# A change to a kernel

A Trainium2 kernel in raw Bass. Each change is traced through the code before it is run; then its result is given, and at the end why.

## The inputs

From the reference program:

~~~python
D_MODEL = 1024
BATCH = 1
SEQ = 1024
DEPTH = 2
DEC_BATCH = 8
DEC_SEQ = 16
PAST_LEN = 256
CHUNK = 64
Q_BLOCK = 128
HEAD_DIM = 64
FOX_HEADS = 4
FOX_DIM = FOX_HEADS * HEAD_DIM
FORGET_BIAS_INIT = 3.0
MLA_HEADS = 8
MLA_NOPE = 64
MLA_ROPE = 32
MLA_V = 64
MLA_Q_RANK = 256
MLA_KV_RANK = 128
MLA_DIM = MLA_HEADS * MLA_V
ROPE_THETA = 10000.0
SWA_HEADS = 4
SWA_KV_HEADS = 2
SWA_DIM = SWA_HEADS * HEAD_DIM
WINDOW = 128
WINDOW_CHUNKS = WINDOW // CHUNK
REL_BUCKETS = 32
REL_MAX_DIST = 128
D_MIX = FOX_DIM + MLA_DIM + SWA_DIM
D_FF = 4 * D_MODEL
SPLIT_SIZES = (FOX_DIM, FOX_DIM, FOX_DIM, FOX_HEADS,
               MLA_Q_RANK, MLA_KV_RANK, MLA_ROPE,
               SWA_DIM, SWA_KV_HEADS * HEAD_DIM, SWA_KV_HEADS * HEAD_DIM)
D_IN = sum(SPLIT_SIZES)
NEG_INF = -1e30
EPS = 1e-6
kernel_name = 'hybrid_fox_mla_swa_stream_step'
_drawn_inputs = setup_inputs
def setup_inputs(seed: int = 0) -> dict:
    key = jax.random.key(seed)
    ks = jax.random.split(key, 23)
    nrm = lambda k, shape, scale=1.0: scale * jax.random.normal(k, shape, jnp.float32)
    swa_len = min(WINDOW, PAST_LEN)
    return {
        'x_prompt': nrm(ks[0], (BATCH, SEQ, D_MODEL)),
        'x_sample': nrm(ks[1], (DEC_BATCH, DEC_SEQ, D_MODEL)),
        'cache_fox_k': nrm(ks[2], (DEPTH, DEC_BATCH, PAST_LEN, FOX_HEADS, HEAD_DIM)),
        'cache_fox_v': nrm(ks[3], (DEPTH, DEC_BATCH, PAST_LEN, FOX_HEADS, HEAD_DIM)),
        'cache_fox_logf': jax.nn.log_sigmoid(FORGET_BIAS_INIT + nrm(ks[4], (DEPTH, DEC_BATCH, PAST_LEN, FOX_HEADS))),
        'cache_mla_ckv': nrm(ks[5], (DEPTH, DEC_BATCH, PAST_LEN, MLA_KV_RANK)),
        'cache_mla_krope': nrm(ks[6], (DEPTH, DEC_BATCH, PAST_LEN, MLA_ROPE)),
        'cache_swa_k': nrm(ks[7], (DEPTH, DEC_BATCH, swa_len, SWA_KV_HEADS, HEAD_DIM)),
        'cache_swa_v': nrm(ks[8], (DEPTH, DEC_BATCH, swa_len, SWA_KV_HEADS, HEAD_DIM)),
        'w_in': nrm(ks[9], (DEPTH, D_MODEL, D_IN), D_MODEL ** -0.5),
        'b_forget': FORGET_BIAS_INIT + nrm(ks[10], (DEPTH, FOX_HEADS), 0.5),
        'g_q_a': 1.0 + nrm(ks[11], (DEPTH, MLA_Q_RANK), 0.05),
        'w_uq': nrm(ks[12], (DEPTH, MLA_Q_RANK, MLA_HEADS * (MLA_NOPE + MLA_ROPE)), MLA_Q_RANK ** -0.5),
        'g_kv_a': 1.0 + nrm(ks[13], (DEPTH, MLA_KV_RANK), 0.05),
        'w_ukv': nrm(ks[14], (DEPTH, MLA_KV_RANK, MLA_HEADS * (MLA_NOPE + MLA_V)), MLA_KV_RANK ** -0.5),
        'swa_sinks': nrm(ks[15], (DEPTH, SWA_HEADS), 0.5),
        'w_out': nrm(ks[16], (DEPTH, D_MIX, D_MODEL), D_MIX ** -0.5),
        'g_attn': 1.0 + nrm(ks[17], (DEPTH, D_MODEL), 0.05),
        'g_mlp': 1.0 + nrm(ks[18], (DEPTH, D_MODEL), 0.05),
        'w_up': nrm(ks[19], (DEPTH, D_MODEL, D_FF), D_MODEL ** -0.5),
        'w_down': nrm(ks[20], (DEPTH, D_FF, D_MODEL), D_FF ** -0.5),
        'rel_bias': nrm(ks[21], (REL_BUCKETS, SWA_HEADS), 0.5),
        'g_final': 1.0 + nrm(ks[22], (D_MODEL,), 0.05),
    }
def setup_inputs(seed=0):
    import zlib
    import numpy as np
    out = dict(_drawn_inputs(seed))
    spreads = {}
    factors = {'g_q_a': 8.0, 'swa_sinks': 38.98}
    for name, (base, spread) in spreads.items():
        noise = np.random.default_rng([zlib.crc32(name.encode()), seed]).standard_normal(out[name].shape)
        drawn = base * np.exp(spread * noise) if base else spread * noise
        out[name] = __import__('jax').numpy.asarray(drawn.astype(out[name].dtype))
    for name, factor in factors.items():
        out[name] = (out[name] * factor).astype(out[name].dtype)
    return out
~~~

## The kernel

This version passes the check below. Parts that the changes do not touch are left out, as marked.

~~~python
from contextlib import ExitStack
import concourse.bass as bass
from concourse import mybir
ALU = mybir.AluOpType
ACT = mybir.ActivationFunctionType
AX_X = mybir.AxisListType.X
F32 = mybir.dt.float32
F32R = mybir.dt.float32r
BF16 = mybir.dt.bfloat16
P = 128
D = 1024
DEPTH = 2
NPT = 8
NT = NPT + 1
TOK = NT * P
KC = D // P
STREAMS, NEW = 8, 16
HD = 64
FOX_H, MLA_H, SWA_H = 4, 8, 4
ROPE, QR, KVR = 32, 256, 128
QK_M = HD + ROPE
FF = 4 * D
NEG = -1e30
EPS = 1e-6
SLABS_IN = [(0, 512), (512, 260), (772, 416), (1188, 512)]
D_IN = 1700
FSLAB = 512
NSLAB = FF // FSLAB
# ... lines 29 to 31 left out
PC_OUT = 8
# ... lines 33 to 65 stand in the diff
    def __init__(self, sem, per_layer, before=0):
        self.sem, self.per_layer, self.before = sem, per_layer, before
    def at(self, layer, k):
        return layer * self.per_layer + (k + self.before)
class Chain:
    def __init__(self, eng, steps, layer):
        self.eng, self.steps, self.layer, self.k = eng, steps, layer, 0
    def link(self, ins):
        self.k += 1
        ins.then_inc(self.steps.sem, 1)
        self.eng.wait_ge(self.steps.sem, self.steps.at(self.layer, self.k))
    def close(self):
        assert self.k == self.steps.per_layer, (self.steps.sem, self.k)
def hybrid_step(nc, a, c, o):
    (y_p, y_s, fk_p, fv_p, lf_p, ckv_p, kr_p, sk_p, sv_p, fk_s, fv_s, lf_s, ckv_s, kr_s, sk_s, sv_s) = o
    with ExitStack() as ctx:
        first = 16512
        def at(name, offset, shape, dt=F32):
            return nc.alloc_sbuf_tensor_at(name, shape, dt, offset=first + offset)
        RING = 0
        RAW = RING + NSLOT * 8192
        HT = RAW + 2 * 4096
        Z = HT + 2 * KC * TOK * 4
# ... lines 89 to 96 left out
        def keep(name, shape, dt=F32):
            n = 2 if dt == BF16 else 4
            for s in shape[1:]:
                n *= s
            t = at(name, top[0], shape, dt)
            top[0] += (n + 31) // 32 * 32
            assert top[0] <= END, (top[0], END)
            return t
        identF = keep("identF", [P, P])
        identB = keep("identB", [P, P], BF16)
        cmaskB = keep("cmaskB", [P, P], BF16)
        mmaskB = keep("mmaskB", [P, P], BF16)
# ... lines 109 to 112 left out
        mhalf = keep("mhalf", [P, 2 * NT])
        one = keep("one", [P, 1])
        epsc = keep("epsc", [P, 2 * NT])
# ... lines 116 to 126 stand in the diff
        logf = keep("logf", [P, NT, FOX_H])
        NRM = Z + 41472
        LATT = NRM + 20480
        qkTf = at("qkTf", Z, [P, 4, TOK])
        Vf = at("Vf", Z + 18432, [P, NT, 256])
        qkTs = at("qkTs", Z + 27648, [P, 3, TOK])
# ... lines 133 to 148 left out
        kTm = at("kTm", HT, [QK_M, MLA_H, NPT * P])
        Vm = at("Vm", HT + 32768, [P, NPT, 512])
        nb8 = at("nb8", HT + 49152, [P, FOX_H, NPT * P])
        bias8 = at("bias8", HT + 65536, [P, SWA_H, 256])
        cs = at("cs", HT + 69632, [P, NT, 2, 16])
        kpeTs = at("kpeTs", HT + 70784, [P, P])
        pbuf = [at(f"pbuf{i}", RING + i * 4096, [P, NPT * P]) for i in range(3)]
        lb = [at(f"lb{i}", RING + i * 2048, [P, FOX_H, P]) for i in range(2)]
        krt = at("krt", RING + 8192, [P, 2, NT, 16])
        ptb = [at(f"ptb{i}", RING + 12288 + i * 2048, [P, 512]) for i in range(2)]
# ... lines 159 to 161 left out
        qTm = [at(f"qTm{i}", RING + 24576 + i * 4096, [QK_M, MLA_H, P]) for i in range(2)]
        omix = [at(f"omix{i}", RING + 32768 + i * 4096, [P, D]) for i in range(2)]
# ... lines 164 to 190 left out
        ps = ctx.enter_context(nc.psum_tensor("ps", [P, 8 * 512], F32))
        def bank(i, n=1):
            return ps[:, i * 512:(i + n) * 512]
# ... lines 194 to 204 left out
        xs_d = nc.dram_tensor("residual_scratch", [NT, P, D], F32).ap()
# ... lines 206 to 209 left out
        def signal(name, per_layer, before=0):
            return Signal(ctx.enter_context(nc.semaphore(name)), per_layer, before)
# ... lines 212 to 248 left out
        sc_mm = signal("scores_ready", len(UNITS))
        sm_done = signal("probs_ready", len(UNITS))
        max_done = signal("max_done", NATTN)
# ... lines 252 to 258 stand in the diff
        mix_out = [signal(f"mix_out{i}", 16 * NPT // 2) for i in range(2)]
# ... lines 260 to 270 left out
        sexp = signal("stream_probs_ready", NI)
        snorm = signal("stream_probs_normalised", NI)
        spt = signal("stream_probs_transposed", NI)
        spt_ev = signal("stream_probsT_copied", NI)
        spv = signal("stream_values_product", NI)
        acc_ev = signal("stream_out_copied", 3)
# ... lines 277 to 283 stand in the diff
        m_lo = signal("mixT_lo", NT)
        out_mm = signal("out_product", 18)
# ... lines 286 to 298 stand in the diff
        dve_chain = signal("dve_chain", DVE_CHAIN)
        pool_chain = signal("pool_chain", POOL_CHAIN)
        toks = [slice(t * P, (t + 1) * P) for t in range(NT)]
        def in_piece(l, s, j):
            c0, w = SLABS_IN[s]
# ... lines 304 to 331 left out
        def _(sp):
            def load(dst, src, sem):
                sp.dma_start(dst, src).then_inc(sem.sem, 16)
# ... lines 335 to 353 left out
            with sp.Fori(0, DEPTH) as l:
# ... lines 355 to 388 left out
                sp.wait_ge(z_ev.sem, z_ev.at(l, 36))
# ... lines 390 to 393 left out
                sp.wait_ge(kr_ok.sem, kr_ok.at(l, 1))
                load(kr_p[l, 0].rearrange("(t p) d -> p t d", p=P), zc[:, 0:NPT, 384:416], prep_out)
                load(kr_s[l].rearrange("s q d -> (s q) d"), zc[:, NPT, 384:416], prep_out)
                sp.wait_ge(lat_ok.sem, lat_ok.at(l, NT))
                load(ckv_p[l, 0].rearrange("(t p) d -> p t d", p=P), zc[:, 0:NPT, 256:384], prep_out)
                load(ckv_s[l].rearrange("s q d -> (s q) d"), zc[:, NPT, 256:384], prep_out)
                sp.wait_ge(lf_ok.sem, lf_ok.at(l, 1))
                load(lf_p[l, 0].rearrange("(t p) h -> p t h", p=P), logf[:, 0:NPT, :], prep_out)
                load(lf_s[l].rearrange("s q h -> (s q) h"), logf[:, NPT, :], prep_out)
# ... lines 403 to 409 stand in the diff
                load(kr_c[:].rearrange("p s a d -> p (s a) d"),
# ... lines 411 to 423 left out
                sp.wait_ge(mixs_ok.sem, mixs_ok.at(l, 1))
                sp.wait_ge(prep_out.sem, prep_out.at(l, 16 * 10))
                for i in range(2):
                    sp.wait_ge(mix_out[i].sem, mix_out[i].at(l, 16 * NPT // 2))
                    sp.wait_ge(stg_out[i].sem, stg_out[i].at(l, stg_out[i].per_layer))
                load(mixin[0][:], mix_d[0], mixin_in[0])
                load(mixin[1][:], mix_d[1], mixin_in[1])
# ... lines 431 to 437 stand in the diff
                for t in range(2, NPT):
                    sp.wait_ge(m_tp.sem, m_tp.at(l, t - 1))
# ... lines 440 to 448 left out
                with sp.Fori(0, NSLAB - 1) as s:
# ... lines 450 to 456 stand in the diff
            yp = y_p.rearrange("b (t p) d -> (b t) p d", p=P)
            for t in range(NT):
                sp.wait_ge(fin["yF_done"].sem, t + 1)
                load(yp[t] if t < NPT else y_s.rearrange("s q d -> (s q) d"), h2buf[t % 2][:], fin[f"yF_out{t % 2}"])
            sp.wait_ge(fin["yF_out0"].sem, 16 * 5)
            sp.wait_ge(fin["yF_out1"].sem, 16 * 4)
            sp.wait_ge(prep_out.sem, prep_out.at(DEPTH - 1, 160))
            for i in range(2):
                sp.wait_ge(stg_out[i].sem, stg_out[i].at(DEPTH - 1, stg_out[i].per_layer))
        @block.gpsimd
        def _(pool):
# ... lines 468 to 472 left out
            with pool.Fori(0, DEPTH) as l:
                chain = Chain(pool, pool_chain, l)
# ... lines 475 to 515 left out
        def _(act):
# ... lines 517 to 519 left out
            nc.scalar.copy(mmaskB[:], constB[:]).then_inc(pro.sem, 1)
# ... lines 521 to 524 left out
            with act.Fori(0, DEPTH) as l:
                chain = Chain(act, act_chain, l)
                def hi(i, slot, w, freed, turn=0):
                    for sem, value in freed:
# ... lines 529 to 531 left out
                def square(t, src, scale, junk, out, done):
                    nc.scalar.activation(junk, src, ACT.Square, scale=scale, accum_out=out).then_inc(done.sem, 1)
# ... lines 534 to 540 stand in the diff
                def norm1(t):
# ... lines 542 to 622 left out
                for i in range(len(UNITS) + LAG):
                    if i >= LAG and is_attn(i - LAG):
                        for ch, blocks in chunks_of(i - LAG):
                            if ch % 2:
                                act.wait_ge(pt_mm.sem, pt_mm.at(l, ch + 1))
                                if ch >= 2:
                                    act.wait_ge(pv_mm.sem, pv_mm.at(l, ch - 1))
# ... lines 630 to 636 stand in the diff
                            nc.scalar.copy(qtok[:].rearrange("p (b g) d -> p b (g d)", b=2),
                                           S.rearrange("p (b n) -> p b n", b=2)[:, :, 0:384]).then_inc(sm_done.sem, 1)
                        elif kind == "q2":
                            act.wait_ge(sc_mm.sem, sc_mm.at(l, i + 1))
                            nc.scalar.copy(qTm[t % 2][:], S[0:QK_M, :].rearrange("p (h n) -> p h n", h=MLA_H)
                                           ).then_inc(sm_done.sem, 1)
# ... lines 643 to 656 stand in the diff
                for i in range(2):
# ... lines 658 to 661 left out
                for i in range(NI + 3):
# ... lines 663 to 673 left out
                            nc.scalar.copy(kc[0:ROPE, 256:512], kt[0:ROPE, 256:512]).then_inc(skt_ev.sem, 1)
# ... lines 675 to 690 stand in the diff
                        if kind == "mla":
                            nc.scalar.copy(olT[:].rearrange("p h s q -> p s h q"),
                                           bank(6, 2).rearrange("p (s h q) -> p s h q", s=STREAMS, h=MLA_H)
# ... lines 694 to 716 left out
                for t in range(NT + 2):
# ... lines 718 to 724 left out
                    if t >= 2:
                        act.wait_ge(tp2.sem, tp2.at(l, t - 1))
                        nc.scalar.copy(hT_hi[:, :, toks[t - 2]],
                                       bank(2 * (t % 2), 2).rearrange("p (k n) -> p k n", k=KC)).then_inc(hi2.sem, 1)
# ... lines 729 to 751 stand in the diff
                            if not (last and n >= 6):
                                split(n)
                with act.Fori(0, NSLAB - 1) as s:
                    turn(s, last=False)
# ... lines 756 to 762 stand in the diff
                                     accum_out=msq[:, t:t + 1]).then_inc(fin["msqF_done"].sem, 1)
        @block.vector
        def _(dve):
            dve.sem_inc(dn_ev.sem, 1)
            dve.wait_ge(const_in.sem, 16 * 6)
            nc.vector.tensor_copy(relbb[:], relb[:].unsqueeze(2).broadcast_to([32, SWA_H, P])).then_inc(pro_dve.sem, 1)
# ... lines 769 to 771 left out
            nc.vector.tensor_tensor(bias_t[:], bias_t[:], band[:].unsqueeze(1).broadcast_to([P, SWA_H, 256]),
                                    ALU.add).then_inc(pro_dve.sem, 1)
            nc.vector.tensor_copy(tab_t[:, :, 0:128], bias_rows[:, 0:128].unsqueeze(1).broadcast_to([P, 4, 128]))
            for s in range(STREAMS):
                rows = slice(64 * (s % 2), 64 * (s % 2) + 64)
# ... lines 777 to 779 left out
            with dve.Fori(0, DEPTH) as l:
                chain = Chain(dve, dve_chain, l)
# ... lines 782 to 840 left out
                for t in range(NT):
# ... lines 842 to 847 left out
                    if t < NPT:
# ... lines 849 to 852 left out
                        else:
                            dve.wait_ge(nb_ok.sem, nb_ok.at(l, t))
                            carry = nb8[:, :, t * P - 1:t * P].broadcast_to([P, FOX_H, P])
                            nc.vector.tensor_tensor(nb8[:, :, toks[t]], src, carry, ALU.add).then_inc(nb_ok.sem, 1)
# ... lines 857 to 860 left out
                for i in range(len(UNITS) + LAG):
                    if i >= LAG and is_attn(i - LAG):
                        for ch, blocks in chunks_of(i - LAG):
                            if ch % 2 == 0:
                                dve.wait_ge(pt_mm.sem, pt_mm.at(l, ch + 1))
                                if ch >= 2:
                                    dve.wait_ge(pv_mm.sem, pv_mm.at(l, ch - 1))
# ... lines 868 to 874 stand in the diff
                            q1, q2 = qtok[:, :, HD:HD + 16], qtok[:, :, HD + 16:HD + 32]
                            cos = cs[:, t, 0, :].unsqueeze(1).broadcast_to([P, MLA_H, 16])
# ... lines 877 to 880 left out
                            chain.link(nc.vector.tensor_tensor(q2, q2, cos, ALU.mult))
                            nc.vector.tensor_tensor(q1, q1, ropet[:, 1], ALU.subtract)
# ... lines 883 to 918 stand in the diff
                    dve.wait_ge(mix_out[i].sem, mix_out[i].at(l, 16 * NPT // 2))
# ... lines 920 to 927 left out
                for h in range(4):
                    r, g = h % 2, h // 2
                    rows = slice(64 * r, 64 * r + 64)
                    nc.vector.tensor_copy(qbdf[rows, g, :, h, :],
                                          qkTf[rows, g, new].rearrange("p (s q) -> p s q", s=STREAMS))
                    rows = slice(64 * g, 64 * g + 64)
# ... lines 934 to 942 left out
                for i in range(NI + 3):
# ... lines 944 to 961 stand in the diff
                        S = bank(2 + n % 2)
                        if kind == "swa":
# ... lines 964 to 973 stand in the diff
                        n = i - 2
                        w = 256 if ITEMS[n][0] == "swa" else 384
# ... lines 976 to 980 left out
# ... lines 981 to 991 stand in the diff
                    add_out(0, t)
                dve.wait_ge(g2_in.sem, g2_in.at(l, 16))
                for t in range(NT + 2):
# ... lines 995 to 998 left out
# ... lines 999 to 1016 stand in the diff
                    turn(s)
                chain.close()
            dve.wait_ge(fin["g_final_in"].sem, 16)
            for t in range(NT):
                dve.wait_ge(fin["rstdF_done"].sem, t + 1)
                nc.vector.scalar_tensor_tensor(h2buf[t % 2][:], x[:, t, :], rstd[:, t:t + 1], g2_bc[:], ALU.mult,
                                               ALU.mult).then_inc(fin["yF_done"].sem, 1)
        @block.tensor
        def _(pe):
            pe.sem_inc(dn_mm.sem, 1)
# ... lines 1027 to 1038 left out
            with pe.Fori(0, DEPTH) as l:
# ... lines 1040 to 1120 left out
                pe.wait_ge(nb_ok.sem, nb_ok.at(l, NPT))
# ... lines 1122 to 1128 stand in the diff
                    if kind == "q1":
# ... lines 1130 to 1135 left out
                    if kind == "q2":
                        pe.wait_ge(rope_ok.sem, rope_ok.at(l, t + 1))
                        for hh in range(MLA_H):
                            last = pe.transpose(S[0:QK_M, hh * P:(hh + 1) * P], qtok[:, hh, :], identF[:])
                        last.then_inc(sc_mm.sem, 1)
# ... lines 1141 to 1191 stand in the diff
                    if attn:
                        probs_transposes(i - LAG)
# ... lines 1194 to 1198 left out
                pe.wait_ge(sm_done.sem, sm_done.at(l, len(UNITS)))
# ... lines 1200 to 1230 left out
                def stream_scores(i):
                    kind, p = ITEMS[i]
                    kc = kcT[i % 2]
                    S = bank(2 + i % 2)
# ... lines 1235 to 1241 left out
                    def add(out, lhs, rhs, start=False, stop=False):
# ... lines 1243 to 1284 left out
                        pe.wait_ge(acc_ev.sem, acc_ev.at(l, 1 if kind == "swa" else 2))
# ... lines 1286 to 1325 left out
                for n in range(2 * NT):
                    half, t = divmod(n, NT)
# ... lines 1328 to 1334 left out
                    if half == 1 and t >= 2:
                        tp_h2(t - 2)
# ... lines 1337 to 1342 stand in the diff
                            if j >= 2:
# ... lines 1344 to 1348 left out
                            pe.wait_ge(lo_done.sem, ready)
# ... lines 1350 to 1356 stand in the diff
                                      [(wh[:, k * P:(k + 1) * P], wl[:, k * P:(k + 1) * P], hT_hi[:, k, cols],
                                        hT_lo[:, k, cols]) for k in range(KC)], up_mm)
                    for i in range(18):
                        t, half = divmod(i, 2)
# ... lines 1361 to 1371 stand in the diff
                                        w_lo[j][:, cols]) for j in range(4)], dn_mm)
# ... lines 1373 to 1383 left out
def shape_constants():
# ... lines 1385 to 1388 left out
    row = np.arange(P)[:, None]
# ... lines 1390 to 1409 left out
    inv = f32(10000.0) ** (f32(-2.0) * np.arange(16, dtype=f32) / f32(ROPE))
# ... lines 1411 to 1413 left out
def kernel(**inputs):
# ... lines 1415 to 1419 left out
    for name in _INS:
        arr = _np.ascontiguousarray(inputs[name])
        arrays[f"in_{name}_dram"] = arr
        ins[name] = nc.dram_tensor(f"in_{name}_dram", arr.shape, mybir.dt.from_np(arr.dtype), kind="ExternalInput").ap()
# ... lines 1424 to 1432 left out
~~~

## The check

Each version is built for the chip and then run in the instruction-level simulator with its race detector on. The run must end, and the outputs must be finite and agree with the reference within bounds. A version can fail by a data race, a semaphore race, a deadlock, NaN or inf, wrong values, a read of memory that it has not written, or a refusal by the build. The simulator fills memory that was never written with NaN and refuses most reads of bytes that still belong to an earlier tile.

## Change 1, to the kernel above

~~~diff
--- before.py
+++ after.py
@@ -33,33 +33,52 @@
 PC_SLAB = 8
 PC = PC_IN + PC_OUT + PC_SLAB * NSLAB
 NSLOT = 6
+HEADS = {"fox": FOX_H, "swa": SWA_H, "mla": MLA_H}
+LAG = 2
+def key_tiles(kind, t):
+    return list(range(max(0, t - 1), t + 1)) if kind == "swa" else list(range(t + 1))
+def head_stride(kind, t):
+    w = P * len(key_tiles(kind, t))
+    if w > 256:
+        return 512 * ((w + 511) // 512)
+    return w if kind == "mla" else 256
+def score_column(kind, t, g):
+    if kind == "fox" and head_stride(kind, t) == 256:
+        g = (0, 2, 1, 3)[g]
+    return g * head_stride(kind, t)
+def tile_units(kind, t):
+    n = min(HEADS[kind], 1024 // head_stride(kind, t))
+    return [(kind, t, h, n) for h in range(0, HEADS[kind], n)]
 UNITS = []
 for _t in range(NPT):
-    UNITS += [("q1", _t, 0), ("fox", _t, 0), ("fox", _t, 1), ("q2", _t, 0), ("fox", _t, 2), ("fox", _t, 3)]
-    UNITS += [("swa", _t, h) for h in range(SWA_H)] + [("mla", _t, h) for h in range(MLA_H)]
-UNITS += [("q1", NPT, 0), ("q2", NPT, 0)]
-LAG = 2
+    _rest = tile_units("fox", _t) + tile_units("swa", _t)
+    _rest = [("q1", _t, 0, 0)] + _rest[:2] + [("q2", _t, 0, 0)] + _rest[2:]
+    if _t == NPT - 1:
+        _rest[-2:-2] = [("q1", NPT, 0, 0)]
+        _rest.append(("q2", NPT, 0, 0))
+    UNITS += _rest + tile_units("mla", _t)
 def is_attn(u):
-    return UNITS[u][0] in ("fox", "swa", "mla")
+    return UNITS[u][3] > 0
 def key_blocks(u):
-    kind, t, _ = UNITS[u]
-    return list(range(max(0, t - 1), t + 1)) if kind == "swa" else list(range(t + 1))
+    return key_tiles(UNITS[u][0], UNITS[u][1])
 ATTN, CHUNK0 = {}, {}
 _chunks = 0
 for _u in range(len(UNITS)):
     if is_attn(_u):
         ATTN[_u] = len(ATTN)
         CHUNK0[_u] = _chunks
-        _chunks += (len(key_blocks(_u)) + 3) // 4
+        _chunks += (len(key_blocks(_u)) * UNITS[_u][3] + 3) // 4
 NATTN, NCHUNK = len(ATTN), _chunks
-ACT_CHAIN, DVE_CHAIN, POOL_CHAIN = 1, 348, 2 * NT + 1
 UNIT_OF = {a: u for u, a in ATTN.items()}
-assert NCHUNK % 2 == 0
+TILE_END = [sum(1 for u in ATTN if UNITS[u][1] <= _t) for _t in range(NPT)]
 def chunks_of(u):
-    blocks = key_blocks(u)
+    blocks = [(g, b) for g in range(UNITS[u][3]) for b in key_blocks(u)]
     return [(CHUNK0[u] + i, blocks[4 * i:4 * i + 4]) for i in range((len(blocks) + 3) // 4)]
 ITEMS = [("fox", p) for p in range(4)] + [("swa", p) for p in range(4)] + [("mla", s) for s in range(STREAMS)]
 NI = len(ITEMS)
+NSWA = sum(1 for u in ATTN if UNITS[u][0] == "swa")
+ACT_CHAIN, POOL_CHAIN = 1, 2 * NT + 1
+DVE_CHAIN = 6 + 2 * NT + (2 * NATTN + NSWA) + (2 * NI + 4)
 SCALE64 = HD ** -0.5
 SCALE_M = QK_M ** -0.5
 class Signal:
@@ -116,11 +135,11 @@
         b_bc = keep("b_bc", [P, FOX_H])
         sink_bc = keep("sink_bc", [P, SWA_H])
         sink_rows = keep("sink_rows", [P, 1])
-        mx = keep("mx", [P, 4])
-        negm = keep("negm", [P, 4])
-        den = keep("den", [P, 4])
-        es = keep("es", [P, 4])
-        rinv = keep("rinv", [P, 4])
+        mx = keep("mx", [P, 4, 8])
+        negm = keep("negm", [P, 4, 8])
+        den = keep("den", [P, 4, 8])
+        es = keep("es", [P, 4, 8])
+        rinv = keep("rinv", [P, 4, 8])
         ffz = keep("ffz", [P, NT, FOX_H])
         ff_t = keep("ff_t", [P, NT, FOX_H])
         ff_l = keep("ff_l", [P, NT, FOX_H])
@@ -252,7 +271,7 @@
         has_waited = signal("dve_has_waited", 0)
         rope_ok = signal("q_rotated", NT)
         pt_mm = signal("probs_transposed", NCHUNK)
-        pt_dve = signal("probsT_copied_dve", NCHUNK // 2)
+        pt_dve = signal("probsT_copied_dve", (NCHUNK + 1) // 2)
         pt_act = signal("probsT_copied_act", NCHUNK // 2)
         pv_mm = signal("values_product", NCHUNK)
         o_ev = signal("head_out_done", NATTN)
@@ -277,7 +296,7 @@
         ol_mm = signal("stream_latent_out_product", 1)
         mixs_ok = signal("stream_mix_done", 1)
         mixin_in = [signal(f"mixin_in{i}", 16 * 4) for i in range(2)]
-        x_in = signal("x_in", 16 * NT)
+        x_in = [signal(f"x_in{t}", 16) for t in range(NT)]
         g2_in = signal("g2_in", 16)
         m_tp = signal("mix_transposed", NPT)
         m_hi = signal("mixT_hi", NT)
@@ -286,13 +305,13 @@
         out_ev = signal("out_added", 18)
         ss2, rs2, h2, tp2, hi2, lo2 = [signal(n, NT) for n in
                                        ("msq2_done", "rstd2_done", "h2_done", "h2_transposed", "hT2_hi", "hT2_lo")]
-        up_mm = signal("up_product", 12 * NSLAB)
-        up_relu = signal("up_relu", 12 * NSLAB)
-        up_sq = signal("up_squared_hi", 12 * NSLAB)
-        up_a = signal("up_squared", 12 * NSLAB)
-        up_lo = signal("up_squared_lo", 12 * NSLAB)
-        dn_mm = signal("down_product", 18 * NSLAB, before=1)
-        dn_ev = signal("down_added", 18 * NSLAB, before=1)
+        up_mm = signal("up_product", 12)
+        up_relu = signal("up_relu", 12)
+        up_sq = signal("up_squared_hi", 12)
+        up_a = signal("up_squared", 12)
+        up_lo = signal("up_squared_lo", 12)
+        dn_mm = signal("down_product", 18, before=1)
+        dn_ev = signal("down_added", 18, before=1)
         xs_out = signal("x_out", 16 * NT, before=32)
         fin = {n: signal(n, 0) for n in ("g_final_in", "msqF_done", "rstdF_done", "yF_done", "yF_out0", "yF_out1")}
         act_chain = signal("act_chain", ACT_CHAIN)
@@ -403,7 +422,7 @@
                 for j in range(2):
                     piece(PC_IN + j, out_piece(l, 0, j))
                 for t in range(NPT):
-                    sp.wait_ge(o_ev.sem, o_ev.at(l, 16 * (t + 1)))
+                    sp.wait_ge(o_ev.sem, o_ev.at(l, TILE_END[t]))
                     load(mix_d[t], omix[t % 2][:], mix_out[t % 2])
                 for s in range(STREAMS):
                     load(ckv_c[:, s], a["cache_mla_ckv"][l, s].rearrange("(a p) d -> p a d", p=P), cache_in)
@@ -431,7 +450,7 @@
                 piece(PC_IN + 2, out_piece(l, 0, 2))
                 piece(PC_IN + 3, out_piece(l, 0, 3))
                 for t in range(NT):
-                    load(x[:, t, :], xs_d[t], x_in)
+                    load(x[:, t, :], xs_d[t], x_in[t])
                 load(g2_bc[:], a["g_mlp"][l].unsqueeze(0).broadcast_to([P, D]), g2_in)
                 piece(PC_IN + 4, out_piece(l, 1, 0))
                 piece(PC_IN + 5, out_piece(l, 1, 1))
@@ -450,7 +469,7 @@
                     turn(s, last=False)
                 turn(NSLAB - 1, last=True)
                 for t in range(NT):
-                    sp.wait_ge(dn_ev.sem, dn_ev.at(l, 18 * (NSLAB - 1) + 2 * t + 2))
+                    sp.wait_ge(dn_ev.sem, dn_ev.at(l * NSLAB + (NSLAB - 1), 2 * t + 2))
                     load(xs_d[t], x[:, t, :], xs_out)
             sp.wait_ge(xs_out.sem, xs_out.at(DEPTH, 0))
             load(g2_bc[:], gF_view, fin["g_final_in"])
@@ -534,7 +553,7 @@
                 def in_hi(i):
                     s, j = divmod(i, 4)
                     if i < NSLOT:
-                        freed = [(dn_mm, dn_mm.at(l, 0))]
+                        freed = [(dn_mm, dn_mm.at(l * NSLAB, 0))]
                     else:
                         freed = [(z_mm, z_mm.at(l, 9 * ((i - NSLOT) // 4 + 1)))]
                     hi(i, i % NSLOT, 2 * SLABS_IN[s][1], freed)
@@ -630,7 +649,7 @@
                                 w = len(blocks) * P
                                 nc.scalar.copy(ptb[1][:, 0:w], bank(5)[:, 0:w]).then_inc(pt_act.sem, 1)
                     if i < len(UNITS):
-                        kind, t, h = UNITS[i]
+                        kind, t, h0, heads = UNITS[i]
                         S = bank(2 * (i % 2), 2)
                         if kind == "q1":
                             act.wait_ge(sc_mm.sem, sc_mm.at(l, i + 1))
@@ -643,14 +662,17 @@
                         else:
                             n = ATTN[i]
                             w = len(key_blocks(i)) * P
-                            c4 = slice(n % 4, n % 4 + 1)
-                            probs = pbuf[n % 3][:, 0:w]
                             act.wait_ge(max_done.sem, max_done.at(l, n + 1))
                             if kind == "swa":
-                                nc.scalar.activation(es[:, c4], sink_bc[:, h:h + 1], ACT.Exp, bias=negm[:, c4])
-                            nc.scalar.activation(probs, S[:, 0:w] if kind == "mla" else probs, ACT.Exp,
-                                                 bias=negm[:, c4], scale=SCALE_M if kind == "mla" else 1.0,
-                                                 accum_out=den[:, c4]).then_inc(sm_done.sem, 1)
+                                nc.scalar.activation(es[:, n % 4, 0:heads], es[:, n % 4, 0:heads], ACT.Exp)
+                            for g in range(heads):
+                                probs = pbuf[n % 3][:, g * w:(g + 1) * w]
+                                c0 = score_column(kind, t, g)
+                                last = nc.scalar.activation(
+                                    probs, S[:, c0:c0 + w] if kind == "mla" else probs, ACT.Exp,
+                                    bias=negm[:, n % 4, g:g + 1], scale=SCALE_M if kind == "mla" else 1.0,
+                                    accum_out=den[:, n % 4, g:g + 1])
+                            last.then_inc(sm_done.sem, 1)
                 act.wait_ge(cache_in.sem, cache_in.at(l, cache_in.per_layer))
                 nc.scalar.copy(maskF[:], maskF_f[:])
                 nc.scalar.copy(winM[:], winM_f[:]).then_inc(st_act.sem, 1)
@@ -675,16 +697,16 @@
                     if 1 <= i <= NI:
                         n = i - 1
                         kind = ITEMS[n][0]
-                        c4 = slice(n % 4, n % 4 + 1)
+                        c4 = (slice(None), n % 4, slice(0, 1))
                         w = 256 if kind == "swa" else 384
                         probs = pbuf[n % 3][:, 0:w]
                         act.wait_ge(smax.sem, smax.at(l, n + 1))
                         if kind == "swa":
-                            nc.scalar.activation(es[:, c4], sink_rows[:, 0:1], ACT.Exp, bias=negm[:, c4])
+                            nc.scalar.activation(es[c4], sink_rows[:, 0:1], ACT.Exp, bias=negm[c4])
                         nc.scalar.activation(probs, probs if kind == "swa" else bank(2 + n % 2)[:, 0:w], ACT.Exp,
-                                             bias=negm[:, c4],
+                                             bias=negm[c4],
                                              scale={"fox": SCALE64, "swa": 1.0, "mla": SCALE_M}[kind],
-                                             accum_out=den[:, c4]).then_inc(sexp.sem, 1)
+                                             accum_out=den[c4]).then_inc(sexp.sem, 1)
                     if i >= 3 and (i - 3 == NI - 1 or ITEMS[i - 3][0] != ITEMS[i - 2][0]):
                         act.wait_ge(spv.sem, spv.at(l, i - 2))
                         kind = ITEMS[i - 3][0]
@@ -729,23 +751,24 @@
                 for j in range(2):
                     hi(MLP0 + j, 4 + j, 1024, [(out_mm, out_mm.at(l, 18))])
                 def turn(s, last):
+                    T = l * NSLAB + s
                     def split(n):
                         kind, j = TURN[n]
                         if kind == "d":
-                            freed = [(dn_mm, dn_mm.at(l, 0) + s * 18)]
+                            freed = [(dn_mm, dn_mm.at(T, 0))]
                         elif kind == "u":
-                            freed = [(up_mm, up_mm.at(l, 3 * (j - 1)) + s * 12)]
+                            freed = [(up_mm, up_mm.at(T, 3 * (j - 1)))]
                         else:
-                            freed = [(up_mm, up_mm.at(l, 3 * (j + 3)) + s * 12)]
+                            freed = [(up_mm, up_mm.at(T, 3 * (j + 3)))]
                         hi(MLP0 + 2 + n, mlp_slot(kind, j), 1024, freed, turn=s)
                     after = {0: [0], 1: [1], 2: [2], 3: [3], 4: [4], 5: [5], 8: [6], 11: [7]}
                     for i in range(12):
                         j, g = divmod(i, NG)
-                        act.wait_ge(up_mm.sem, up_mm.at(l, i + 1) + s * 12)
+                        act.wait_ge(up_mm.sem, up_mm.at(T, i + 1))
                         if i >= 2:
-                            act.wait_ge(up_lo.sem, up_lo.at(l, i - 1) + s * 12)
+                            act.wait_ge(up_lo.sem, up_lo.at(T, i - 1))
                         nc.scalar.activation(rbuf[i % 2][:], bank(i % 4)[:, 0:TOKG], ACT.Relu).then_inc(up_relu.sem, 1)
-                        act.wait_ge(up_relu.sem, up_relu.at(l, i + 1) + s * 12)
+                        act.wait_ge(up_relu.sem, up_relu.at(T, i + 1))
                         nc.scalar.activation(aT_hi[:, j, g * TOKG:(g + 1) * TOKG], rbuf[i % 2][:],
                                              ACT.Square).then_inc(up_sq.sem, 1)
                         for n in after.get(i, ()):
@@ -756,7 +779,7 @@
                 turn(NSLAB - 1, last=True)
                 chain.close()
             for t in range(NT):
-                act.wait_ge(dn_ev.sem, dn_ev.at(DEPTH, 0))
+                act.wait_ge(dn_ev.sem, dn_ev.at(DEPTH * NSLAB, 0))
                 if t >= 2:
                     act.wait_ge(fin[f"yF_out{t % 2}"].sem, 16 * (t // 2))
                 nc.scalar.activation(h2buf[t % 2][:], x[:, t, :], ACT.Square, scale=D ** -0.5,
@@ -868,7 +891,7 @@
                                 w = len(blocks) * P
                                 nc.vector.tensor_copy(ptb[0][:, 0:w], bank(4)[:, 0:w]).then_inc(pt_dve.sem, 1)
                     if i < len(UNITS):
-                        kind, t, h = UNITS[i]
+                        kind, t, h0, heads = UNITS[i]
                         S = bank(2 * (i % 2), 2)
                         if kind == "q1":
                             dve.wait_ge(sm_done.sem, sm_done.at(l, i + 1))
@@ -883,36 +906,45 @@
                             nc.vector.tensor_tensor(q2, q2, ropet[:, 0], ALU.add).then_inc(rope_ok.sem, 1)
                         elif kind != "q2":
                             n = ATTN[i]
-                            w = len(key_blocks(i)) * P
-                            c4 = slice(n % 4, n % 4 + 1)
+                            w, stride = len(key_blocks(i)) * P, head_stride(kind, t)
+                            m, nm = mx[:, n % 4, 0:heads], negm[:, n % 4, 0:heads]
                             dve.wait_ge(sc_mm.sem, sc_mm.at(l, i + 1))
                             if n >= 3:
                                 dve.wait_ge(pt_mm.sem, pt_mm.at(l, chunks_of(UNIT_OF[n - 3])[-1][0] + 1))
                             if kind == "mla":
-                                chain.link(nc.vector.tensor_reduce(mx[:, c4], S[:, 0:w], AX_X, ALU.max))
+                                scores = S[:, 0:heads * stride].rearrange("p (g n) -> p g n", g=heads)[:, :, 0:w]
+                                chain.link(nc.vector.tensor_reduce(m, scores, AX_X, ALU.max))
                             else:
                                 dve.sem_inc(has_waited.sem, 1)
-                                table = nb8[:, h, 0:w] if kind == "fox" else bias8[:, h, 256 - w:256]
-                                chain.link(nc.vector.tensor_tensor_reduce(
-                                    pbuf[n % 3][:, 0:w], S[:, 0:w], table, SCALE64,
-                                    -3e38 if kind == "fox" else sink_bc[:, h:h + 1], ALU.add, ALU.max, mx[:, c4]))
-                            nc.vector.tensor_scalar(negm[:, c4], mx[:, c4], -SCALE_M if kind == "mla" else -1.0,
+                                for g in range(heads):
+                                    h, c0 = h0 + g, score_column(kind, t, g)
+                                    table = nb8[:, h, 0:w] if kind == "fox" else bias8[:, h, 256 - w:256]
+                                    last = nc.vector.tensor_tensor_reduce(
+                                        pbuf[n % 3][:, g * w:(g + 1) * w], S[:, c0:c0 + w], table,
+                                        SCALE64, -3e38 if kind == "fox" else sink_bc[:, h:h + 1], ALU.add, ALU.max,
+                                        mx[:, n % 4, g:g + 1])
+                                chain.link(last)
+                            if kind == "swa":
+                                nc.vector.tensor_tensor(es[:, n % 4, 0:heads], sink_bc[:, 0:heads], m, ALU.subtract)
+                            nc.vector.tensor_scalar(nm, m, -SCALE_M if kind == "mla" else -1.0,
                                                     None, ALU.mult).then_inc(max_done.sem, 1)
                     if i >= LAG and is_attn(i - LAG):
                         u = i - LAG
-                        kind, t, h = UNITS[u]
+                        kind, t, h0, heads = UNITS[u]
                         n = ATTN[u]
-                        c4 = slice(n % 4, n % 4 + 1)
+                        sums, inv = den[:, n % 4, 0:heads], rinv[:, n % 4, 0:heads]
                         dve.wait_ge(sm_done.sem, sm_done.at(l, u + 1))
                         if kind == "swa":
-                            chain.link(nc.vector.tensor_tensor(den[:, c4], den[:, c4], es[:, c4], ALU.add))
-                        chain.link(nc.vector.reciprocal(rinv[:, c4], den[:, c4]))
+                            chain.link(nc.vector.tensor_tensor(sums, sums, es[:, n % 4, 0:heads], ALU.add))
+                        chain.link(nc.vector.reciprocal(inv, sums))
                         dve.wait_ge(pv_mm.sem, pv_mm.at(l, chunks_of(u)[-1][0] + 1))
-                        if n % 16 == 0 and t >= 2:
+                        if t >= 2 and n == TILE_END[t - 1]:
                             dve.wait_ge(mix_out[t % 2].sem, mix_out[t % 2].at(l, 16 * (t // 2)))
-                        c0 = {"fox": 0, "mla": 256, "swa": 768}[kind] + h * HD
-                        nc.vector.tensor_scalar(omix[t % 2][:, c0:c0 + HD], bank(6 + n % 2)[:, 0:HD], rinv[:, c4],
-                                                None, ALU.mult).then_inc(o_ev.sem, 1)
+                        c0 = {"fox": 0, "mla": 256, "swa": 768}[kind] + h0 * HD
+                        nc.vector.tensor_tensor(omix[t % 2][:, c0:c0 + heads * HD].rearrange("p (g d) -> p g d", g=heads),
+                                                bank(6 + n % 2)[:, 0:heads * HD].rearrange("p (g d) -> p g d", g=heads),
+                                                inv.unsqueeze(2).broadcast_to([P, heads, HD]),
+                                                ALU.mult).then_inc(o_ev.sem, 1)
                 dve.wait_ge(cache_in.sem, cache_in.at(l, cache_in.per_layer))
                 dve.wait_ge(sm_done.sem, sm_done.at(l, len(UNITS)))
                 for i in range(2):
@@ -944,18 +976,18 @@
                     if 2 <= i < NI + 2:
                         n = i - 2
                         kind = ITEMS[n][0]
-                        c4 = slice(n % 4, n % 4 + 1)
+                        c4 = (slice(None), n % 4, slice(0, 1))
                         w = 256 if kind == "swa" else 384
                         dve.wait_ge(sexp.sem, sexp.at(l, n + 1))
                         if kind == "swa":
-                            chain.link(nc.vector.tensor_tensor(den[:, c4], den[:, c4], es[:, c4], ALU.add))
-                        chain.link(nc.vector.reciprocal(rinv[:, c4], den[:, c4]))
-                        nc.vector.tensor_scalar(pbuf[n % 3][:, 0:w], pbuf[n % 3][:, 0:w], rinv[:, c4], None,
+                            chain.link(nc.vector.tensor_tensor(den[c4], den[c4], es[c4], ALU.add))
+                        chain.link(nc.vector.reciprocal(rinv[c4], den[c4]))
+                        nc.vector.tensor_scalar(pbuf[n % 3][:, 0:w], pbuf[n % 3][:, 0:w], rinv[c4], None,
                                                 ALU.mult).then_inc(snorm.sem, 1)
                     if 1 <= i <= NI:
                         n = i - 1
                         kind, p = ITEMS[n]
-                        c4 = slice(n % 4, n % 4 + 1)
+                        c4 = (slice(None), n % 4, slice(0, 1))
                         dve.wait_ge(ssc.sem, ssc.at(l, n + 1))
                         if n >= 3:
                             dve.wait_ge(spt.sem, spt.at(l, n - 2))
@@ -964,10 +996,10 @@
                             dve.sem_inc(has_waited.sem, 1)
                             chain.link(nc.vector.tensor_tensor_reduce(
                                 pbuf[n % 3][:, 0:256], S[:, 0:256], tabS[:, p, :], SCALE64, sink_rows[:, 0:1],
-                                ALU.add, ALU.max, mx[:, c4]))
+                                ALU.add, ALU.max, mx[c4]))
                         else:
-                            chain.link(nc.vector.tensor_reduce(mx[:, c4], S[:, 0:384], AX_X, ALU.max))
-                        nc.vector.tensor_scalar(negm[:, c4], mx[:, c4],
+                            chain.link(nc.vector.tensor_reduce(mx[c4], S[:, 0:384], AX_X, ALU.max))
+                        nc.vector.tensor_scalar(negm[c4], mx[c4],
                                                 {"fox": -SCALE64, "swa": -1.0, "mla": -SCALE_M}[kind], None,
                                                 ALU.mult).then_inc(smax.sem, 1)
                     if 2 <= i < NI + 2:
@@ -981,11 +1013,12 @@
                 dve.wait_ge(mixs_ok.sem, mixs_ok.at(l, 1))
                 def add_out(half, t):
                     n = half * NT + t
+                    if half == 0:
+                        dve.wait_ge(x_in[t].sem, x_in[t].at(l, 16))
                     dve.wait_ge(out_mm.sem, out_mm.at(l, n + 1))
                     xs = x[:, t, half * 512:(half + 1) * 512]
                     nc.vector.tensor_tensor(xs, bank(4 + n % 4), xs, ALU.add).then_inc(out_ev.sem, 1)
                 hT_low(0, mix_source(0), m_hi, m_lo)
-                dve.wait_ge(x_in.sem, x_in.at(l, 16 * NT))
                 for t in range(NT):
                     if t + 1 < NT:
                         hT_low(t + 1, mix_source(t + 1), m_hi, m_lo)
@@ -999,18 +1032,19 @@
                     if t >= 2:
                         hT_low(t - 2, tbank(t - 2), hi2, lo2)
                 def turn(s):
+                    T = l * NSLAB + s
                     for i in range(12):
                         j, g = divmod(i, NG)
                         r = rbuf[i % 2][:]
                         cols = slice(g * TOKG, (g + 1) * TOKG)
-                        dve.wait_ge(up_sq.sem, up_sq.at(l, i + 1) + s * 12)
+                        dve.wait_ge(up_sq.sem, up_sq.at(T, i + 1))
                         nc.vector.tensor_tensor(r, r, r, ALU.mult).then_inc(up_a.sem, 1)
-                        dve.wait_ge(up_a.sem, up_a.at(l, i + 1) + s * 12)
+                        dve.wait_ge(up_a.sem, up_a.at(T, i + 1))
                         nc.vector.tensor_tensor(aT_lo[:, j, cols], r, aT_hi[:, j, cols],
                                                 ALU.subtract).then_inc(up_lo.sem, 1)
                     for i in range(18):
                         t, half = divmod(i, 2)
-                        dve.wait_ge(dn_mm.sem, dn_mm.at(l, i + 1) + s * 18)
+                        dve.wait_ge(dn_mm.sem, dn_mm.at(T, i + 1))
                         xs = x[:, t, half * 512:(half + 1) * 512]
                         nc.vector.tensor_tensor(xs, bank(4 + i % 4), xs, ALU.add).then_inc(dn_ev.sem, 1)
                 with dve.Fori(0, NSLAB) as s:
@@ -1122,7 +1156,7 @@
                 pe.wait_ge(kv_dve.sem, kv_dve.at(l, 12))
                 pe.wait_ge(kv_act.sem, kv_act.at(l, 12))
                 def scores(u):
-                    kind, t, h = UNITS[u]
+                    kind, t, h0, heads = UNITS[u]
                     S = bank(2 * (u % 2), 2)
                     if u >= 2:
                         pe.wait_ge(sm_done.sem, sm_done.at(l, u - 1))
@@ -1141,51 +1175,54 @@
                         return
                     blocks = key_blocks(u)
                     k0, w = blocks[0] * P, len(blocks) * P
-                    if kind == "fox":
-                        rows = slice(64 * (h % 2), 64 * (h % 2) + 64)
-                        q, keys, mask = qkTf[rows, h // 2, toks[t]], qkTf[rows, 2 + h // 2, :], cmaskB
-                    elif kind == "swa":
-                        rows = slice(64 * (h // 2), 64 * (h // 2) + 64)
-                        q, keys, mask = qkTs[rows, h % 2, toks[t]], qkTs[rows, 2, :], None
-                    else:
-                        q, keys, mask = qTm[t % 2][:, h, :], kTm[:, h, :], mmaskB
-                        if h == 0:
-                            pe.wait_ge(sm_done.sem, sm_done.at(l, UNITS.index(("q2", t, 0)) + 1))
-                    for c0 in range(0, w, 512):
-                        c1 = min(w, c0 + 512)
-                        masked = mask is not None and c1 == w
-                        last = pe.matmul(S[:, c0:c1], q, keys[:, k0 + c0:k0 + c1], start=True, stop=not masked)
-                        if masked:
-                            last = pe.matmul(S[:, w - P:w], identB[:], mask[:], start=False, stop=True)
+                    if kind == "mla" and h0 == 0:
+                        pe.wait_ge(sm_done.sem, sm_done.at(l, UNITS.index(("q2", t, 0, 0)) + 1))
+                    for g in (0, 2, 1, 3) if kind == "swa" else range(heads):
+                        h, s0 = h0 + g, score_column(kind, t, g)
+                        if kind == "fox":
+                            rows = slice(64 * (h % 2), 64 * (h % 2) + 64)
+                            q, keys, mask = qkTf[rows, h // 2, toks[t]], qkTf[rows, 2 + h // 2, :], cmaskB
+                        elif kind == "swa":
+                            rows = slice(64 * (h // 2), 64 * (h // 2) + 64)
+                            q, keys, mask = qkTs[rows, h % 2, toks[t]], qkTs[rows, 2, :], None
+                        else:
+                            q, keys, mask = qTm[t % 2][:, h, :], kTm[:, h, :], mmaskB
+                        for c0 in range(0, w, 512):
+                            c1 = min(w, c0 + 512)
+                            masked = mask is not None and c1 == w
+                            out = S[:, s0:s0 + w]
+                            last = pe.matmul(out[:, c0:c1], q, keys[:, k0 + c0:k0 + c1], start=True, stop=not masked)
+                            if masked:
+                                last = pe.matmul(out[:, w - P:w], identB[:], mask[:], start=False, stop=True)
                     last.then_inc(sc_mm.sem, 1)
                 def probs_transposes(u):
                     n = ATTN[u]
                     pe.wait_ge(sm_done.sem, sm_done.at(l, u + 1))
-                    k0 = key_blocks(u)[0]
+                    tiles = key_blocks(u)
                     for ch, blocks in chunks_of(u):
                         if ch >= 2:
                             done = pt_act if ch % 2 else pt_dve
                             pe.wait_ge(done.sem, done.at(l, ch // 2))
-                        for i, b in enumerate(blocks):
-                            last = pe.transpose(bank(4 + ch % 2)[:, i * P:(i + 1) * P],
-                                                pbuf[n % 3][:, (b - k0) * P:(b - k0 + 1) * P], identF[:])
+                        for i, (g, b) in enumerate(blocks):
+                            c0 = (g * len(tiles) + b - tiles[0]) * P
+                            last = pe.transpose(bank(4 + ch % 2)[:, i * P:(i + 1) * P], pbuf[n % 3][:, c0:c0 + P],
+                                                identF[:])
                         last.then_inc(pt_mm.sem, 1)
                 def values(u):
-                    kind, t, h = UNITS[u]
+                    kind, t, h0, heads = UNITS[u]
                     n = ATTN[u]
-                    out = bank(6 + n % 2)[:, 0:HD]
                     if n >= 2:
                         pe.wait_ge(o_ev.sem, o_ev.at(l, n - 1))
                     every = key_blocks(u)
                     for ch, blocks in chunks_of(u):
                         done = pt_act if ch % 2 else pt_dve
                         pe.wait_ge(done.sem, done.at(l, ch // 2 + 1))
-                        for i, b in enumerate(blocks):
+                        for i, (g, b) in enumerate(blocks):
                             vals = {"fox": Vf, "swa": Vs, "mla": Vm}[kind]
-                            vh = h // 2 if kind == "swa" else h
+                            vh = (h0 + g) // 2 if kind == "swa" else h0 + g
                             v = vals[:, b, vh * HD:(vh + 1) * HD]
-                            last = pe.matmul(out, ptb[ch % 2][:, i * P:(i + 1) * P], v, start=(b == every[0]),
-                                             stop=(b == every[-1]))
+                            last = pe.matmul(bank(6 + n % 2)[:, g * HD:(g + 1) * HD], ptb[ch % 2][:, i * P:(i + 1) * P],
+                                             v, start=(b == every[0]), stop=(b == every[-1]))
                         last.then_inc(pv_mm.sem, 1)
                 for i in range(len(UNITS) + LAG):
                     attn = i >= LAG and is_attn(i - LAG)
@@ -1337,6 +1374,7 @@
                 tp_h2(NT - 2)
                 tp_h2(NT - 1)
                 def turn(s, first):
+                    T = l * NSLAB + s
                     for i in range(12):
                         j, g = divmod(i, NG)
                         if g == 0:
@@ -1350,7 +1388,7 @@
                         if first and i == 0:
                             pe.wait_ge(lo2.sem, lo2.at(l, NT))
                         if i >= 4:
-                            pe.wait_ge(up_relu.sem, up_relu.at(l, i - 3) + s * 12)
+                            pe.wait_ge(up_relu.sem, up_relu.at(T, i - 3))
                         wh, wl = w_hi[4 + j % 2], w_lo[4 + j % 2]
                         cols = slice(g * TOKG, (g + 1) * TOKG)
                         split_product(bank(i % 4)[:, 0:TOKG],
@@ -1361,11 +1399,11 @@
                         if i == 0:
                             pe.wait_ge(lo_done.sem, lo_done.at(l, piece_index("d", 3) + 1) + s * PC_SLAB)
                         if half == 0 and t % 3 == 0:
-                            pe.wait_ge(up_lo.sem, up_lo.at(l, 10 + t // 3) + s * 12)
+                            pe.wait_ge(up_lo.sem, up_lo.at(T, 10 + t // 3))
                         if i < 4:
-                            pe.wait_ge(dn_ev.sem, dn_ev.at(l, 0) + s * 18)
+                            pe.wait_ge(dn_ev.sem, dn_ev.at(T, 0))
                         else:
-                            pe.wait_ge(dn_ev.sem, dn_ev.at(l, i - 3) + s * 18)
+                            pe.wait_ge(dn_ev.sem, dn_ev.at(T, i - 3))
                         cols = slice(half * 512, (half + 1) * 512)
                         split_product(bank(4 + i % 4),
                                       [(aT_hi[:, j, toks[t]], aT_lo[:, j, toks[t]], w_hi[j][:, cols],
~~~

### Trace

1. The hunks, in order.
- Constants: `UNITS` entries become `(kind, t, h0, heads)`; new `head_stride`, `score_column`, `TILE_END`, `DVE_CHAIN` formula; the even-`NCHUNK` assert goes.
- `mx`, `negm`, `den`, `es`, `rinv` become `[P, 4, 8]`.
- `pt_dve` counts `(NCHUNK + 1) // 2`; `x_in` becomes one semaphore per tile.
- `up_*`, `dn_*` count per slab, indexed by `T = l * NSLAB + s` on SP, ACT, DVE, PE.
- SP: the `mix_d[t]` store waits on `TILE_END[t]`.
- ACT attention: `es` is exponentiated in place; one Exp per head.
- Stream parts: `c4` becomes a 3-index.
- DVE attention: one reduce per head, a new subtract writes `es`, one output multiply into `omix`.
- PE: several heads per score pair of banks (0-1, 2-3), transposes into banks 4/5, values into banks 6/7.

2. Units by hand. Fox: t=0,1 stride 256, one unit of 4 heads; t=2,3 stride 512, two units of 2; t=4..7 stride 1024, four units of 1. Total 2+4+16 = 22. Swa: w=128 or 256, stride 256, one unit of 4 heads per tile, `NSWA` = 8. Mla: t=0 stride 128, one unit of 8; t=1 two of 4; t=2,3 four of 2; t=4..7 eight of 1; total 1+2+8+32 = 43. `NATTN` = 73, `TILE_END` = 3, 7, 14, 21, 34, 47, 60, 73. The t=0 order is q1, fox, swa, q2, mla.

3. Does `DVE_CHAIN` match the links? New: 6+18+(146+8)+(32+4) = 214. Old 348: attention 128·2+32 = 288, streams 36, rest 24 = 6+18. Each unit still links once at the max, once at the reciprocal, once more for swa. The subtract into `es` is not linked, and the formula has no term for it. `close()` holds.

4. Chunks: fox 1,2,3+3,4+4,16·2 = 49; swa 1+7·2 = 15; mla 2,4,12,16,32·2 = 98. `NCHUNK` = 162, even, so `pt_dve` and `pt_act` both count 81. An odd total would have broken the `ptb` alternation across layers; it does not arise.

5. Slab renumbering. Old `dn_mm.at(l, 0) + s*18` = 144l+1+18s; new `at(8l+s, 0)` = 18(8l+s)+1, equal. SP's old value 144l+126+2t+2+1 equals the new 18(8l+7)+2t+2+1. `dn_ev.at(DEPTH * NSLAB, 0)` = 289 as before. `up_mm.at(T, 3*(j-1))` = 96l+12s+3(j-1), also equal. The body of SP's turn (in lines 440-448) and PE's lines 1344-1348 are left out; the wait printed after the latter is on `lo_done`, a piece signal, which keeps its counts.

6. `x_in[t]`: one DMA of 16 per layer, and `add_out(0, t)` waits for 16(l+1) before reading `x[:, t]`. The half-1 add follows later on the same tile's data after that wait. Eight more semaphores come out of the 256 on the core, of which some are reserved.

7. The new `es` path. DVE issues, after `chain.link(last)`:
`tensor_tensor(es[:, n % 4, 0:heads], sink_bc[:, 0:heads], m, subtract)` with no increment, then `tensor_scalar(nm, m, ...).then_inc(max_done.sem, 1)`. ACT waits on `max_done` ≥ n+1 and reads `es`. Is the `es` write covered? The Trainium skill's PSUM page states that the Scalar and Vector queues are strict FIFO and that an increment attached to an engine instruction fires on its completion; the increment sits on the later instruction of the same queue. The rope pair `tensor_tensor(q1, ...)` followed by an incrementing `tensor_tensor(q2, ...)` has this shape. `h0` = 0 with 4 heads for swa, so `sink_bc[:, 0:4]` is right. `m` includes the sink as the reduce's initial value, so sink − m ≤ 0 and Exp stays finite even with sinks scaled by 38.98. ACT's in-place Exp precedes `last.then_inc(sm_done)`, which DVE awaits before `sums + es`.

8. Reuse of slot n%4. Swa units have n = 1, 4, 9, 16, 25, 38, 51, 64. DVE's earlier read of an `es` slot is chain-linked, so its later write is ordered. ACT's write of `den` slot n waits on `max_done` n+1, issued by DVE after the linked reciprocal of unit n−4. `rinv` slot n is rewritten after DVE waits on `pv_mm` and `sm_done` values that follow PE's wait on `o_ev` n−1; closed.

9. Score placement. Fox t=0: columns (0,512,256,768) for g=0..3, so rows 0-63 heads (0, 2) use the first bank and rows 64-127 heads (1, 3) the second. Fox t=2: g=0 in the first bank, g=1 in the second. Each head's `start=True` matmul is followed at once by its `start=False` mask matmul, so no open group has its bits cleared; head 2's start clears head 0's bits only after head 0's group ended, and the data stay. Swa: columns g·256, heads 0,1 (rows 0-63) in the first bank, heads 2,3 (rows 64-127) in the second; order 0,2,1,3. The skill's PSUM page forbids different row tiles writing one bank together; here the score matmuls into each bank come from one row tile within a unit (the mask matmuls, with `identB`, take all 128 rows). Mla t=0: 8×128 columns, none crossing column 512.

10. Across units: the bank pair of unit u−2 is reused at u after PE's wait on `sm_done` u−1, which follows DVE's reduces through `max_done`. Within a unit DVE reads the scores (fox, swa) or DVE then ACT (mla), serialized by `max_done`.

11. `pbuf` width: heads·w is at most 1024 (fox t=1 4·256, mla t=3 2·512). The transpose offset `(g*len(tiles) + b - tiles[0])*P` equals g·w plus the block offset, matching the writes. The mla reduce view `S[:, 0:heads*stride]` cut to `0:w` reads only written columns: t=2 reads 0:384 and 512:896.

12. Values: head g accumulates into columns g·64 of bank 6+n%2, blocks ordered g-major, so each group closes before the next `start`. 8 heads fill 512 columns, one bank. The output `tensor_tensor` has one PSUM input and a broadcast SBUF input; legal. `c0`+heads·64 is at most 256+512 = 768 for mla, 1024 for swa.

13. `omix` reuse: the first attention unit of tile t has n = `TILE_END[t-1]` and waits on `mix_out`. SP's store of tile t−2 needs `o_ev` `TILE_END[t-2]`, already reached. No cycle.

14. Reordered q units. t=7: q1_7, f, f, q2_7, f, q1_8, f, swa, q2_8, mla×8. q1_8's ACT copy overwrites `qtok`; q2_7's PE transposes read it, and ACT waited on `sc_mm` for q2_7 earlier. q2_8 writes `qTm[0]`, last read by tile 6's mla scores, which precede on PE before `sc_mm` of q2_8; tile 7 uses `qTm[1]`. q1_{t+1} follows q2_t by at least one unit. PE's q2 at u=3 waits on `rope_ok` 1 from DVE at i=0; no later dependency. The q1 lines 1130-1135 are left out. Deadlock check at t=0: DVE's wait at n=3 for `pt_mm` of unit n=0, issued by PE at i=3, is met.

15. Weighing. Counts, offsets and banks close on the printed lines. The riskiest new access is ACT's read of `es` written by the unlinked DVE subtract, closed by the `max_done` increment on the next DVE instruction; if the detector does not credit that order, a data race comes first. Second is the PSUM sharing of score banks among heads, closed by `score_column`. The forecast is a pass.

Verdict before the run: it passes the check (chance of passing: 70 in 100).

### Result

The version passed the check.

## Why change 1 passed

A near version failed with a data race:

~~~text
PsumBankConflict: PSUM bank conflict (core 0): PE WRITE(ps) and the earlier PE WRITE(ps) both use PSUM bank 2, partitions 0-31, and nothing orders them: the earlier instruction is PE instruction #1100 and engine PE is only synchronized with PE instructions through #1095. PSUM collision: two Tensor Engine matmuls from different row tiles (stationary operands at SBUF partitions 0 and 64, tiling mode 64x128) write the same PSUM bank quadrant (partitions 0-127 and 0-127) without ordering. The PE array runs different row tiles of one tiling mode concurrently; on trn2 this is NRT error 1004 (PSUM_COLLISION) at 4 or more fp32 columns per matmul and silently wrong sums at 1-2 columns.
[cut]
~~~

From that version to this one (the hunks that bear on the fault; 3 others are left out):

~~~diff
--- before.py
+++ after.py
@@ -40,5 +40,11 @@
 def head_stride(kind, t):
     w = P * len(key_tiles(kind, t))
-    return w if w <= 256 else 512 * ((w + 511) // 512)
+    if w > 256:
+        return 512 * ((w + 511) // 512)
+    return w if kind == "mla" else 256
+def score_column(kind, t, g):
+    if kind == "fox" and head_stride(kind, t) == 256:
+        g = (0, 2, 1, 3)[g]
+    return g * head_stride(kind, t)
 def tile_units(kind, t):
     n = min(HEADS[kind], 1024 // head_stride(kind, t))
@@ -1168,9 +1175,9 @@
                         return
                     blocks = key_blocks(u)
-                    k0, w, stride = blocks[0] * P, len(blocks) * P, head_stride(kind, t)
+                    k0, w = blocks[0] * P, len(blocks) * P
                     if kind == "mla" and h0 == 0:
                         pe.wait_ge(sm_done.sem, sm_done.at(l, UNITS.index(("q2", t, 0, 0)) + 1))
-                    for g in range(heads):
-                        h = h0 + g
+                    for g in (0, 2, 1, 3) if kind == "swa" else range(heads):
+                        h, s0 = h0 + g, score_column(kind, t, g)
                         if kind == "fox":
                             rows = slice(64 * (h % 2), 64 * (h % 2) + 64)
@@ -1184,5 +1191,5 @@
                             c1 = min(w, c0 + 512)
                             masked = mask is not None and c1 == w
-                            out = S[:, g * stride:g * stride + w]
+                            out = S[:, s0:s0 + w]
                             last = pe.matmul(out[:, c0:c1], q, keys[:, k0 + c0:k0 + c1], start=True, stop=not masked)
                             if masked:
~~~

The weak point is several heads sharing one score pair `bank(2 * (u % 2), 2)` with no PE wait between them. The deciding rule is on the Trainium skill's PSUM page, and the message repeats it: matmuls from different row tiles of one tiling mode must not write one bank quadrant unordered. Fox heads alternate row tiles through `64 * (h % 2)`.

In the near version `head_stride` returned `w`, which is 128 at t=0, and `out = S[:, g * stride:g * stride + w]` put heads 0 to 3 at columns 0, 128, 256 and 384. The t=0 fox unit is u=1, so all four heads wrote bank 2, from partitions 0 and 64. That matches the message; the likely pair is two of these heads' score matmuls.

Here `return w if kind == "mla" else 256` and `g = (0, 2, 1, 3)[g]` move the heads to columns 0, 512, 256 and 768. Rows 0-63 use the first bank and rows 64-127 the second. The 256 stride also splits swa heads 0,1 from 2,3, which in the near version shared bank 0 at t=0 (not run).

The kernel before the change had one head per unit, and the wait on `sm_done` at `u - 1` ordered reuse of a pair. The pass settles nothing about the chip.

The trace in hindsight. Step 9 decided it; step 15 ranked that risk second, behind `es`.

Step 4 is false. "fox 1,2,3+3,4+4,16·2 = 49": a two-head unit at t=2 or t=3 has 6 or 8 blocks, so 2 chunks; fox is 1+2+4+4+32 = 43. "mla 2,4,12,16,32·2 = 98" is 2+4+8+8+64 = 86. "`NCHUNK` = 162" is 43+15+86 = 144, and "both count 81" is 72. The total stays even. Step 4's remark that an odd total would have broken the `ptb` alternation is also false: chunk numbers restart at 0 in each layer, and `(NCHUNK + 1) // 2` for `pt_dve` counts an odd total correctly.

Two smaller slips: step 1's "one reduce per head" holds for fox and swa only, since mla has one `tensor_reduce` per unit. Step 8 names the wrong wait for `rinv`: the reciprocal of unit n comes before that unit's `pv_mm` wait, so the order comes from unit n−1's `pv_mm`, which follows PE's wait on `o_ev` n−2.

The result settles, for the simulator only, that the `max_done` increment covers the unlinked `es` subtract of step 7. Steps 5 and 14 rested partly on left-out lines (the slab turns and the q1 matmuls).

To carry over. When a change packs several heads' score matmuls into shared PSUM banks with no wait between them, list each head's stationary start partition and output bank for every tile width, the narrowest included, and check that no bank quadrant receives two row tiles of one tiling mode.
